# A change to a kernel

A Trainium2 kernel in Tile. Each change is traced through the code before it is run; then its result is given, and at the end why.

## The inputs

From the reference program:

~~~python
D_MODEL = 1024
BATCH = 1
SEQ = 1024
DEPTH = 1
DEC_BATCH = 8
DEC_SEQ = 1
PAST_LEN = 8192
PAGE_SIZE = 128
D_SSD = D_MODEL
SSD_HEADDIM = 64
H_SSD = D_SSD // SSD_HEADDIM
SSD_GROUPS = 2
SSD_STATE = 128
CONV_K = 4
CONV_DIM = D_SSD + 2 * SSD_GROUPS * SSD_STATE
SSD_CHUNK = 128
D_RWKV = D_MODEL
HD_RWKV = 64
H_RWKV = D_RWKV // HD_RWKV
W_RANK = 64
A_RANK = 64
G_RANK = 128
RWKV_PROJ = 3 * D_RWKV + W_RANK + A_RANK + G_RANK
RWKV_LN_EPS = 64e-5
D_IN = D_SSD + CONV_DIM + H_SSD + RWKV_PROJ + 2 * D_MODEL
N_MEM = 256
MEM_HEADS = 4
MEM_HD = D_MODEL // MEM_HEADS
N_KEYS = 128
N_EXPERTS = N_KEYS * N_KEYS
PEER_HEADS = 8
PEER_DKEY = 256
PEER_HALF = PEER_DKEY // 2
PEER_TOPK = 16
PEER_BLOCK = 128
NORM_EPS = 1e-6
kernel_name = 'hybrid_ssd_rwkv7_peer_decode_step'
~~~

The reference program's inputs, by name, type and shape:

~~~text
x_prompt: float32 [1, 1024, 1024]
x_sample: float32 [8, 1, 1024]
mem_prompt: float32 [1, 256, 1024]
state_ssm: float32 [1, 8, 16, 64, 128]
state_conv: float32 [1, 8, 3, 1536]
state_wkv: float32 [1, 8, 16, 64, 64]
state_shift: float32 [1, 8, 3328]
cache_mem_k: float32 [1, 8, 256, 4, 256]
cache_mem_v: float32 [1, 8, 256, 4, 256]
norm_mix_w: float32 [1, 1024]
w_in: float32 [1, 1024, 7952]
conv_w: float32 [1, 4, 1536]
conv_b: float32 [1, 1536]
dt_bias: float32 [1, 16]
a_log: float32 [1, 16]
d_skip: float32 [1, 16]
ssd_norm_w: float32 [1, 1024]
rwkv_mu: float32 [1, 3328]
rwkv_w0: float32 [1, 1024]
rwkv_w2: float32 [1, 64, 1024]
rwkv_a0: float32 [1, 1024]
rwkv_a2: float32 [1, 64, 1024]
rwkv_g2: float32 [1, 128, 1024]
rwkv_k_k: float32 [1, 1024]
rwkv_k_a: float32 [1, 1024]
rwkv_r_k: float32 [1, 16, 64]
rwkv_ln_w: float32 [1, 1024]
rwkv_ln_b: float32 [1, 1024]
w_out: float32 [1, 1024, 1024]
norm_mem_w: float32 [1, 1024]
mem_norm_w: float32 [1, 1024]
w_mk: float32 [1, 1024, 1024]
w_mv: float32 [1, 1024, 1024]
w_mq: float32 [1, 1024, 1024]
w_mo: float32 [1, 1024, 1024]
norm_ffn_w: float32 [1, 1024]
w_pq: float32 [1, 1024, 2048]
sub_keys: float32 [1, 8, 2, 128, 128]
expert_u: float32 [1, 16384, 1024]
expert_v: float32 [1, 16384, 1024]
norm_final_w: float32 [1024]
~~~

## The kernel

This version passes the check below. Parts that the changes do not touch are left out, as marked.

~~~python
import math
from contextlib import ExitStack
import concourse.bass as bass
from concourse import mybir
from concourse._compat import with_exitstack
F32 = mybir.dt.float32
F32R = mybir.dt.float32r
I32 = mybir.dt.int32
U32 = mybir.dt.uint32
BF = mybir.dt.bfloat16
AF = mybir.ActivationFunctionType
OP = mybir.AluOpType
AX = mybir.AxisListType
P = 128
D = 1024
NS = 8
GROUPS = ((0, 2), (2, 2), (4, 2), (6, 2))
TMAX = 256
Z0, XBC0, DT0, RW0, GS0, GR0 = 0, 1024, 2560, 2576, 5904, 6928
EC = math.exp(-0.5)
NCAND = 50
ROWS = ((0, 1, 16), (1, 1, 8), (2, 1, 5), (3, 1, 4), (4, 1, 3), (5, 3, 2), (8, 8, 1))
NQ3, NG4, NXA, NK1, NU, NUT, NVX, NVS, NW, NAC = 26, 6, 2, 5, 5, 4, 4, 6, 3, 1
NQ3B, NSC = 5, 3
TAIL_DOTS = ()
ORDER = 0
SATT = (0, 3)
MPOS = 2
SPLIT = (0,)
POOL_DOTS = (2, 6, 10, 14)
NEARLY = 0
VPOS = 16
LATE_SLOTS = ()
ACT_A = range(0, 32, 2)
POOL_B = range(0, 32)
PB = 16
GATHERED = ((0, 1), (0,), ())
PE_SLOTS = ()
def ap4(a, offset, dims):
    return bass.AP(tensor=a.tensor, offset=a.offset + offset, ap=dims)
@with_exitstack
def decode_layer(ctx, tc, I, O):
    nc = tc.nc
    kept = ctx.enter_context(tc.tile_pool(name="kept", bufs=1))
    we = ctx.enter_context(tc.tile_pool(name="we", bufs=1))
    fronts = ctx.enter_context(ExitStack())
    rows_of = fronts.enter_context(tc.tile_pool(name="rows_of", bufs=1))
    const = fronts.enter_context(tc.tile_pool(name="const", bufs=1))
    wk = fronts.enter_context(tc.tile_pool(name="wk", bufs=1))
    psp = ctx.enter_context(tc.tile_pool(name="psp", bufs=1, space=bass.MemoryType.PSUM))
    dr = ctx.enter_context(tc.tile_pool(name="dr", bufs=1, space=bass.MemoryType.DRAM))
    V, S, G, T = nc.vector, nc.scalar, nc.gpsimd, nc.tensor
    load = nc.sync.dma_start
    uid = [0]
    of_experts = {"xa", "acc", "ssm", "act", "cf", "idx", "gate", "dg", "dgs", "six", "sgt", "sact", "ssf"}
    pools = {tag: rows_of for tag in ("U", "q3b", "sc", "gsum")}
    def t(tag, shape, bufs, dt=F32):
        uid[0] += 1
        return (we if tag in of_experts else pools.get(tag, pools.get("wd", wk))).tile(shape, dt, tag=tag, name=f"{tag}_{uid[0]}", bufs=bufs)
    def n_u():
        return NUT if "wd" in pools else NU
    def rowt():
        return t("U", [P, D], n_u())
    def q3():
        return t("q3", [P, 2, TMAX], NQ3)
    def q3b():
        return t("q3b", [P, 2, TMAX], NQ3B)
    def qw():
        return t("qw", [P, 2, TMAX + NS], 4)
    def g4():
        return t("g4", [P, D], NG4)
    def k1():
        return t("k1", [P, 256], NK1)
    def f2():
        return t("f2", [P, 512], 4)
    def pst(tag, bufs):
        uid[0] += 1
        return psp.tile([P, 512], F32, tag=tag, name=f"{tag}_{uid[0]}", bufs=bufs)
    def pp():
        return pst("pp", 2)
    def tp():
        return pst("tp", 1)
    def pg():
        return pst("pg", 1)
    def pc():
        return pst("pc", 2)
    def pv():
        uid[0] += 1
        return psp.tile([P, D], F32, tag="pv", name=f"pv_{uid[0]}", bufs=1)
    def mm(out, a, b, first=True, last=True):
        T.matmul(out, a, b, start=first, stop=last)
    def copy(out, in_, scale=None, bias=None):
        if bias is not None:
            S.activation(out, in_, AF.Identity, scale=scale if scale is not None else 1.0, bias=bias)
        else:
            S.activation(out, in_, AF.Copy, scale=scale if scale is not None else 1.0)
    def gtt(out, a, b, op):
        G.tensor_tensor(out, a, b, op=op)
    ident = kept.tile([P, P], F32, name="ident")
    G.memset(ident, 0.0)
    G.affine_select(out=ident, in_=ident, compare_op=OP.not_equal, fill=1.0, base=0,
                    pattern=[[-1, P]], channel_multiplier=1)
    ones = kept.tile([P, P], F32, name="ones")
    G.memset(ones, 1.0)
    triu = const.tile([P, P], F32, name="triu")
    G.affine_select(out=triu, in_=ones, compare_op=OP.is_ge, fill=0.0, base=0,
                    pattern=[[1, P]], channel_multiplier=-1)
    maskg = const.tile([P, 2, 64], F32, name="maskg")
    for hf in range(2):
        sl = slice(hf * 64, hf * 64 + 64)
        G.affine_select(out=maskg[sl, 0, :], in_=ones[sl, :64], compare_op=OP.is_gt, fill=0.0, base=0,
                        pattern=[[1, 64]], channel_multiplier=-1)
        G.affine_select(out=maskg[sl, 1, :], in_=ones[sl, :64], compare_op=OP.is_ge, fill=0.0, base=0,
                        pattern=[[1, 64]], channel_multiplier=-1)
    rmask = const.tile([P, TMAX // 64, 64], F32, name="rmask")
    G.memset(rmask, 1.0)
    G.memset(rmask[:, :, 0:1], 0.0)
    sel4 = const.tile([P, 2, 32], F32, name="sel4")
# ... lines 119 to 122 left out
    sel4t = const.tile([P, 2, P], F32, name="sel4t")
# ... lines 124 to 128 left out
    blk8 = kept.tile([P, NS], F32, name="blk8")
    G.affine_select(out=blk8, in_=ones[:, :NS], compare_op=OP.is_ge, fill=0.0, base=0,
                    pattern=[[-16, NS]], channel_multiplier=1)
    G.affine_select(out=blk8, in_=blk8, compare_op=OP.is_ge, fill=0.0, base=15,
                    pattern=[[16, NS]], channel_multiplier=-1)
    iota = kept.tile([P, P], F32, name="iota")
    G.iota(iota, pattern=[[1, P]], base=0, channel_multiplier=0, allow_small_or_imprecise_dtypes=True)
    niota = kept.tile([P, P], F32, name="niota")
    copy(niota, iota, scale=-1.0)
    iota50 = iota[:, :NCAND]
    eps = kept.tile([P, 4], F32, name="eps")
    for i, e in enumerate((1e-6, 16e-6, 64e-5, 0.0)):
        G.memset(eps[:, i:i + 1], e)
    halfc = const.tile([P, 1], F32, name="halfc")
# ... lines 143 to 155 left out
    cols = const.tile([P, at + at2], F32, name="cols")
# ... lines 157 to 161 left out
    def col(name, i, n=1):
        return cols[:, spots[name] + i:spots[name] + i + n]
# ... lines 164 to 169 left out
    ka1 = const.tile([P, 8], F32, name="ka1")
    V.tensor_scalar(ka1, col("rwkv_k_a", 0, 8), -1.0, 1.0, op0=OP.mult, op1=OP.add)
    omu = const.tile([P, 26], F32, name="omu")
    V.tensor_scalar(omu, col("rwkv_mu", 0, 26), -1.0, 1.0, op0=OP.mult, op1=OP.add)
    def rowb(dst, name, off, n, parts=P):
        load(dst, ap4(I[name], off, [[0, parts], [1, n]]))
    dtb = const.tile([P, 16], F32, name="dtb")
    rowb(dtb, "dt_bias", 0, 16)
    alog = const.tile([P, 16], F32, name="alog")
# ... lines 179 to 181 left out
    dsk = const.tile([P, 16], F32, name="dsk")
    rowb(dsk, "d_skip", 0, 16)
    finw = kept.tile([8, P], F32, name="finw")
    load(finw, ap4(I["norm_final_w"], 0, [[P, 8], [1, P]]))
    wdt = const.tile([P, 8, 16], F32, name="wdt")
    w_in = I["w_in"][0]
    load(wdt, w_in[:, DT0:DT0 + 16].rearrange("(k p) c -> p k c", p=P))
    st = const.tile([P, D], F32, name="st")
    G.memset(st, 0.0)
    rst = const.tile([P, 8, 64], F32, name="rst")
    G.memset(rst, 0.0)
    TT = [const.tile([P, 8, 64], F32, name=f"TT_{i}") for i in range(2)]
# ... lines 194 to 196 left out
    halo = const.tile([P, 12, 3], F32, name="halo")
    G.memset(halo, 0.0)
    shl = const.tile([P, 26], F32, name="shl")
    G.memset(shl, 0.0)
    x2_d = dr.tile([SEQ_ALL, D], F32, name="x2_d")
    xb_d = dr.tile([SEQ_ALL, D], F32, name="xb_d")
    kt_d = dr.tile([2, P, 4, 256], F32, name="kt_d")
    v_d = dr.tile([2, P, D], F32, name="v_d")
    nd_d = [dr.tile([TMAX // 2, 32, 32], F32, name=f"nd_{i}") for i in range(2)]
    td_d = [dr.tile([TMAX // 2, 32, 32], F32, name=f"td_{i}") for i in range(2)]
    def rstd(ss, n, w, scale, e):
        S.activation(ss[:n, :w], ss[:n, :w], AF.Sqrt, scale=scale, bias=eps[:n, e:e + 1])
        V.reciprocal(ss[:n, :w], ss[:n, :w])
    def sumsq(x, n, ss, j=None):
        j = f2().bitcast(BF) if j is None else j
        S.activation(j[:n, :], x, AF.Square, accum_out=ss)
    def weights(w, c0, n=256, split=False):
        x = t("w", [P, 8, 256], NW)
        load(x[:, :, :n], w[:, c0:c0 + n].rearrange("(k p) c -> p k c", p=P))
        return parts(x) if split else x
    class Parts:
        def __init__(self, n):
            self.hi = [t("qw", [P, 2, TMAX + NS], 4, F32R) for _ in range(4)]
            self.lo = [t(tag, [P, D], bufs, F32R)[:, :3 * n].rearrange("p (k x) -> p k x", k=3)
                       for tag, bufs in (("U", n_u()), ("U", n_u()), ("xa", NXA))]
        def of(self, k, s):
            return self.hi[k // 2][:, k % 2, s], self.lo[k // 3][:, k % 3, s]
    def parts(wt):
        hi = [t("U", [P, D], n_u(), F32R).rearrange("p (k x) -> p k x", k=4) for _ in range(2)]
        lo = t("w", [P, 8, 256], NW, F32R)
        for i in range(2):
            k4 = slice(4 * i, 4 * i + 4)
            copy(hi[i], wt[:, k4, :])
            (V if i else G).tensor_tensor(lo[:, k4, :], wt[:, k4, :], hi[i].bitcast(F32), op=OP.subtract)
        return [(hi[k // 4][:, k % 4, :], lo[:, k, :]) for k in range(8)]
    def three(out, a, b, first, last):
        for i, (x, y) in enumerate(((a[0], b[0]), (a[0], b[1]), (a[1], b[0]))):
            mm(out, x, y, first and i == 0, last and i == 2)
    def to_cols(x, n, dst, t0, wname=None):
        for hf in range(2):
            p = tp()
            for j in range(4):
                c = hf * 4 + j
                T.transpose(p[:, j * P:j * P + n], x[:, c * P:(c + 1) * P], ident[:n, :n])
            for j2 in range(2):
                src = p.rearrange("p (j t) -> p j t", j=4)[:, 2 * j2:2 * j2 + 2, :n]
                if isinstance(dst, Parts):
                    for j in range(2):
                        k = hf * 4 + 2 * j2 + j
                        hi, lo = dst.of(k, slice(t0, t0 + n))
                        copy(hi, src[:, j], scale=col(wname, k))
                        V.scalar_tensor_tensor(lo, src[:, j], col(wname, k), hi.bitcast(F32),
                                               op0=OP.mult, op1=OP.subtract)
                    continue
                out = dst[hf * 2 + j2][:, :, t0:t0 + n]
                if wname:
                    for j in range(2):
                        copy(out[:, j], src[:, j], scale=col(wname, hf * 4 + 2 * j2 + j))
                else:
                    copy(out, src)
    def by_channel(wt, j, h, n, p):
        for k in range(8):
            if isinstance(h, Parts):
                three(p[:, :n], [x[:, j * P:(j + 1) * P] for x in wt[k]], h.of(k, slice(0, n)), k == 0, k == 7)
            else:
                mm(p[:, :n], wt[:, k, j * P:(j + 1) * P], h[k // 2][:, k % 2, :n], k == 0, k == 7)
    def by_token(wt, h, t0, n, p, nw=256):
        for k in range(8):
            if isinstance(h, Parts):
                three(p[:n, :nw], h.of(k, slice(t0, t0 + n)), wt[k], k == 0, k == 7)
            else:
                mm(p[:n, :nw], h[k // 2][:, k % 2, t0:t0 + n], wt[:, k, :nw], k == 0, k == 7)
    kt2_d = dr.tile([2, P, 8, P], F32, name="kt2_d")
    def memory():
        def cols4(dst, x, b):
            p = pv()
            for c in range(8):
                T.transpose(p[:, c * P:(c + 1) * P], x[:, c * P:(c + 1) * P], ident)
            for c in range(8):
                copy(dst[c // 4][:, c % 4, b * P:(b + 1) * P], p[:, c * P:(c + 1) * P], scale=col("mem_norm_w", c))
        def weights4(name, c0):
            w = [t("xa", [P, D], NXA).rearrange("p (k c) -> p k c", k=4) for _ in range(2)]
            for i in range(2):
                load(w[i], I[name][0, i * 512:(i + 1) * 512, c0:c0 + 256].rearrange("(k p) c -> p k c", p=P))
            return w
        mt = [rowt().rearrange("p (k x) -> p k x", k=4) for _ in range(2)]
        ss = t("ssm", [P, 2], 1)
        for b in range(2):
            x = rowt()
            load(x, I["mem_prompt"][0, b * P:(b + 1) * P, :])
            j = t("acc", [P, D], NAC)
            S.activation(j, x, AF.Square, accum_out=ss[:, b:b + 1])
            rstd(ss[:, b:b + 1], P, 1, 1.0 / D, 0)
            copy(x, x, scale=ss[:, b:b + 1])
            cols4(mt, x, b)
        kt = [rowt().rearrange("p (c m) -> p c m", c=4) for _ in range(2)]
        for i in range(4):
            w = weights4("w_mk", i * 256)
            p = pv()
            for j in range(2):
                for k in range(8):
                    mm(p[:, j * 512:j * 512 + 256], w[k // 4][:, k % 4, j * P:(j + 1) * P], mt[k // 4][:, k % 4, :],
                       k == 0, k == 7)
            copy(kt[i // 2][:, (i % 2) * 2:(i % 2) * 2 + 2, :], p.rearrange("p (j x) -> p j x", j=2)[:, :, 0:256])
        for i in range(2):
            load(kt_d[i], kt[i])
        for b in range(2):
            k = t("acc", [P, D], NAC)
            p = pv()
            for c in range(8):
                T.transpose(p[:, c * P:(c + 1) * P], kt[c // 4][:, c % 4, b * P:(b + 1) * P], ident)
            copy(k, p)
            load(O["mem_k_prompt"][0, 0, b * P:(b + 1) * P].rearrange("m h d -> m (h d)"), k)
        vt = [rowt() for _ in range(2)]
        for i in range(4):
            w = weights4("w_mv", i * 256)
            p = pv()
            for b in range(2):
                for k in range(8):
                    mm(p[:, b * 512:b * 512 + 256], mt[k // 4][:, k % 4, b * P:(b + 1) * P], w[k // 4][:, k % 4, :],
                       k == 0, k == 7)
            for b in range(2):
                copy(vt[b][:, i * 256:(i + 1) * 256], p[:, b * 512:b * 512 + 256])
        for b in range(2):
            load(v_d[b], vt[b])
            load(O["mem_v_prompt"][0, 0, b * P:(b + 1) * P].rearrange("m h d -> m (h d)"), vt[b])
    smp = {"raw": const.tile([P, 38, NS], F32, name="sraw"), "dt": const.tile([NS, 2, 16], F32, name="sdt"),
           "gl": const.tile([P, NS], F32, name="sgl"),
           "q": const.tile([P, 8, NS], F32, name="sqT"), "o": const.tile([P, 8, NS], F32, name="soT"),
           "sc": dr.tile([NS, 8, 256], F32, name="sc_d"), "x1": dr.tile([NS, D], F32, name="x1_d"),
           "ys": dr.tile([NS, D], F32, name="ys_d"), "yr": dr.tile([NS, D], F32, name="yr_d")}
    class Best:
        def __init__(self, n, nh):
            self.n, self.nh = n, nh
            x = q3b().rearrange("p j x -> p (j x)")
            self.s, self.i, self.f = (x[:, i * P:i * P + nh * 32].rearrange("p (h c k) -> p h c k", h=nh, c=2)
                                      for i in range(3))
            self.i = self.i.bitcast(U32)
            self.tops, self.posu = (x[:, 384 + i * 64:384 + i * 64 + nh * 16].rearrange("p (h k) -> p h k", h=nh)
                                    for i in range(2))
            self.posu = self.posu.bitcast(U32)
            self.posf, self.idf = (x[:, P + i * 64:P + i * 64 + nh * 16].rearrange("p (h k) -> p h k", h=nh)
                                   for i in range(2))
        def top16(self, x, v, i):
            V.max(v[:, 0:8], x)
            V.max_index(i[:, 0:8], v[:, 0:8], x)
            V.match_replace(x, v[:, 0:8], x, -3.0e38)
            V.max(v[:, 8:16], x)
            V.max_index(i[:, 8:16], v[:, 8:16], x)
        def add(self, sc, h):
            for j in range(2):
                self.top16(sc[:self.n, j * P:(j + 1) * P], self.s[:self.n, h, j, :], self.i[:self.n, h, j, :])
        def pairs(self, idx, gate):
            n, nh, s_, fi, tops, posf, idf = self.n, self.nh, self.s, self.f, self.tops, self.posf, self.idf
# ... lines 351 to 355 left out
            for i0, m, j in ROWS:
                for dst, src in ((cs, s_), (ci, fi)):
                    V.tensor_tensor(dst[:n, :, off:off + m * j].rearrange("p h (a c) -> p h a c", a=m),
                                    src[:n, :, 0, i0:i0 + m].unsqueeze(3).to_broadcast([n, nh, m, j]),
                                    src[:n, :, 1, None, 0:j].to_broadcast([n, nh, m, j]), op=OP.add)
                off += m * j
            for h in range(nh):
# ... lines 363 to 371 left out
            V.tensor_copy(idx[:n], idf[:n])
            V.tensor_tensor(gate[:n], tops[:n], tops[:n, :, 0:1].to_broadcast([n, nh, 16]), op=OP.subtract)
            S.activation(gate[:n], gate[:n], AF.Exp)
            gs = t("gsum", [P, 4], 2)
# ... lines 376 to 378 left out
    def front(gi):
        b0, nb = GROUPS[gi]
        sa, sm, sc_ = gi == 0, gi == 1, gi == 2
        TP = nb * P
        TT_ = TP + (NS if sa else 0)
# ... lines 384 to 388 left out
        def src_x(i):
            return I["x_prompt"][0, (b0 + i) * P:(b0 + i + 1) * P, :] if i < nb else I["x_sample"][:, 0, :]
        ss = t("ss", [P, 4], 4)
        for i, (t0, n) in enumerate(blocks):
# ... lines 393 to 398 left out
        for i, (t0, n) in enumerate(blocks):
# ... lines 400 to 404 left out
        def aside_satt(n):
            for _ in range(n if sc_ else 0):
                next(satt)
# ... lines 408 to 424 left out
        for b, (t0, n) in enumerate(blocks if sa else blocks[:nb]):
# ... lines 426 to 471 left out
                def cw(k):
                    return col("conv_w", k * 12 + ct)
# ... lines 474 to 492 left out
        def ch(ct, t0, n):
            return xb[ct // 2][:, ct % 2, t0:t0 + n]
# ... lines 495 to 512 left out
            def hb(a, n=8):
                return a.unsqueeze(2).to_broadcast([P, n, 64])
            def h3(a):
                return a.rearrange("p (h c) -> p h c", c=64)
# ... lines 517 to 581 left out
        if sm:
# ... lines 583 to 585 left out
            for g in range(2):
                s5 = slice(g * 512, g * 512 + 512)
                V.scalar_tensor_tensor(mg[nb][:NS, s5], mg[nb][:NS, s5], ss[:NS, 0:1], ssdw[g][:NS, :],
                                       op0=OP.mult, op1=OP.mult)
        def mix(wt, ct0, dst):
            for j in range(2):
                ct = ct0 + j
                p = pp()
                by_channel(wt, j, hT, TT_, p)
                copy(dst[:, j, :TP], p[:, :TP], scale=omu[:, ct:ct + 1])
                if sa:
                    copy(smp["raw"][:, 12 + ct, :], p[:, TP:TT_])
                copy(shl[:, ct:ct + 1], p[:, TP - 1:TP])
                V.scalar_tensor_tensor(dst[:, j, 1:TP], p[:, 0:TP - 1], col("rwkv_mu", ct), dst[:, j, 1:TP],
                                       op0=OP.mult, op1=OP.add)
            V.tensor_tensor(dst[:, :, 0], dst[:, :, 0], sm_[:, ct0:ct0 + 2], op=OP.add)
        lor = q3()
        wt = weights(w_in, RW0 + 3072, split=sa)
# ... lines 604 to 612 left out
        LT, BK = [], []
        def c4(x):
            return x[:, :, :TP].rearrange("p j (c x) -> p j c x", x=64)
# ... lines 616 to 630 left out
        for q in range(4):
# ... lines 632 to 649 left out
            for j in range(2):
# ... lines 651 to 653 left out
                V.scalar_tensor_tensor(kk[:, j, :TP], k_[:, j, :TP], col("rwkv_k_k", ct), p[:, :TP],
                                       op0=OP.mult, op1=OP.mult)
                kf = f2()
                copy(kf[:, :TP], ta[:, j, :TP], scale=col("rwkv_k_a", ct), bias=ka1[:, ct:ct + 1])
                V.tensor_tensor(k_[:, j, :TP], k_[:, j, :TP], kf[:, :TP], op=OP.mult)
# ... lines 659 to 681 left out
            for j in range(2):
# ... lines 683 to 687 left out
                for s in range(2):
# ... lines 689 to 692 left out
                    V.tensor_tensor(bk[sl, :, o:o + 64], c4(k_)[sl, j], c4(cum)[sl, j], op=OP.mult)
                LT.append(l)
                BK.append(bk)
            for b in range(nb):
                p = tp()
                for c in range(2):
                    for j in range(2):
                        l, bk = LT[2 * q + j], BK[2 * q + j]
                        for s in range(2):
                            sl = slice(s * 64, s * 64 + 64)
                            x = (c * 2 + j) * 64
                            mm(p[sl, x:x + 64], l[sl, 2 * b + c, 0:64], bk[sl, 2 * b + c, 64 - 64 * s:128 - 64 * s])
                nt = f2()
                copy(nt[:, :256], p[:, :256])
                n3 = nt[:, :256].rearrange("p (c j i) -> p c j i", c=2, j=2)
# ... lines 708 to 715 left out
        stt = sf.rearrange("p (a c) -> p a c", a=32)
        tmp = f2()
        load(sn[:npart], ndg[:npart])
        G.memset(sf[:npart], 0.0)
# ... lines 720 to 727 left out
        for i in range(4):
            wt = weights(w_in, GS0 + i * 256, split=sa)
            s2 = slice(i * 256, i * 256 + 256)
            for b, (t0, n) in enumerate(body):
                p = pp()
                by_token(wt, hT, t0, n, p)
                th = f2()
                S.activation(th[:n, :256], p[:n, :256], AF.Tanh, scale=0.5)
                V.scalar_tensor_tensor(mg[b][:n, s2], th[:n, :256], 1.0, mg[b][:n, s2], op0=OP.add, op1=OP.mult)
        gg = [[q3().rearrange("p j x -> p (j x)") for _ in range(2)] for _ in range(nb)]
        for q in range(4):
            qs = slice(q * 256, q * 256 + 256)
            g2 = k1()
            load(g2, I["rwkv_g2"][0, :, qs])
            wt = weights(w_in, GR0 + q * 256, split=sa)
            for b, (t0, n) in enumerate(body):
                p = pp()
                by_token(wt, hT, t0, n, p)
                th = f2()
                S.activation(th[:n, :256], p[:n, :256], AF.Tanh, scale=0.5)
                p2 = pc()
# ... lines 749 to 752 left out
                else:
                    mm(p2[:n, :256], smp["gl"], g2)
                    V.scalar_tensor_tensor(th[:n, :256], th[:n, :256], 1.0, p2[:n, :256], op0=OP.add, op1=OP.mult)
                    gy = f2()
                    load(gy[:n, :256], smp["yr"][:, qs])
                    V.tensor_tensor(gy[:n, :256], th[:n, :256], gy[:n, :256], op=OP.mult)
                    V.tensor_tensor(mg[nb][:n, qs], mg[nb][:n, qs], gy[:n, :256], op=OP.add)
        if gi == 0 and MPOS == 0:
            memory()
            keys()
        lnw = []
        for hh in range(2):
            x = g4()
            rowb(x[:, 0:512], "rwkv_ln_w", hh * 512, 512)
            rowb(x[:, 512:1024], "rwkv_ln_b", hh * 512, 512)
            lnw.append(x)
        def scan(b):
            yq = [q3().rearrange("p j x -> p (j x)") for _ in range(2)]
            for c in range(2):
                ch_ = 2 * b + c
                cr = slice(c * 64, c * 64 + 64)
                sls = [slice(s * 64, s * 64 + 64) for s in range(2)]
                tx = t("tx", [64, 1536], 1)
                t32 = tx[0:32, 0:D].rearrange("p (f s a j) -> p f s a j", f=2, s=2, a=8)
                tr = tx[32:64, 0:D].rearrange("p (f s a j) -> p f s a j", f=2, s=2, a=8)
                n21 = tx[0:32, D:1536].rearrange("p (s a j) -> p s a j", s=2, a=8)
                wsb = tx[32:64, D:1536].rearrange("p (s a j) -> p s a j", s=2, a=8)
                for hf in range(2):
                    r0 = hf * nch * 16 + ch_ * 16
                    load(t32[:, hf].rearrange("p s a j -> p (s a) j"), tdg[r0:r0 + 16].rearrange("x t j -> t x j"))
                V.transpose(tx[32:64, 0:D], tx[0:32, 0:D])
                tt = TT[ch_ % 2]
                for s in range(2):
                    copy(tt[s * 64:s * 64 + 32, :, 0:32], tr[:, 0, s])
                    copy(tt[s * 64 + 32:s * 64 + 64, :, 32:64], tr[:, 1, s])
                km = f2().rearrange("p (a x) -> p a x", a=8)
                E = [[q3().rearrange("p j (a x) -> p (j a) x", x=P) for _ in range(2)] for _ in range(2)]
                for g in range(2):
                    g4_ = slice(4 * g, 4 * g + 4)
                    for s, sl in enumerate(sls):
# ... lines 793 to 796 left out
                        b_ = 64 - 64 * s
                        copy(n21[:, s, g4_], p4[b_:b_ + 32, :, 0, 32:64])
                        V.tensor_tensor(E[s][g][:, :, 64:128], p4[:, :, 1, :],
                                        maskg[:, 1, None, :].to_broadcast([P, 4, 64]), op=OP.mult)
# ... lines 801 to 809 left out
                for s in range(2):
                    for a in range(8):
                        x = (s * 8 + a) * 32
                        mm(p[0:32, x:x + 32], n21[:, s, a, :], t32[:, 0, s, a, :])
                copy(wsb, p[0:32, :].rearrange("p (s a j) -> p s a j", s=2, a=8))
                p = tp()
                for s in range(2):
                    for a in range(8):
                        mm(p[s * 64:s * 64 + 32, a * 32:a * 32 + 32], wsb[:, s, a, :], tr[:, 1, s, a, :])
                for s in range(2):
                    sl = slice(s * 64, s * 64 + 32)
                    copy(tt[sl, :, 32:64], p[sl, :256].rearrange("p (a j) -> p a j", a=8))
                uv = g4().rearrange("p (s x) -> p s x", s=2)
                def by_parity(x):
                    return x.rearrange("p (a s v) -> p s a v", s=2, v=64)
# ... lines 825 to 829 left out
                for a in range(8):
                    ac = slice(a * 64, a * 64 + 64)
                    for s, sl in enumerate(sls):
                        mm(px[sl, ac], LT[a][sl, ch_, 0:64], rst[sl, a, :], True, False)
                        mm(px[sl, ac], km[sl, a, :], uv[sl, s, ac], False, True)
                x = f2()
                copy(x, px)
                pu = pc()
# ... lines 838 to 861 left out
            for hh in range(2):
# ... lines 863 to 865 left out
                V.tensor_scalar(m_, m_, -1.0 / 64, None, op0=OP.mult)
                sq = f2()
                for h in range(8):
                    hs = slice(h * 64, h * 64 + 64)
# ... lines 870 to 885 left out
        def final_states():
            for i in range(2):
                p = tp()
                for j in range(4):
                    T.transpose(p[0:64, j * P:(j + 1) * P], rst[:, 4 * i + j, :], ident)
                o = f2()
                copy(o[0:64, :], p[0:64, :])
                load(O["wkv_prompt"][0, 0, 8 * i:8 * i + 8].rearrange("h v k -> v h k"),
                     o[0:64, :].rearrange("p (h k) -> p h k", h=8))
            p = tp()
            T.transpose(p[:26, :P], shl, ident)
            o = f2()
            copy(o[:26, :P], p[:26, :P])
            load(ap4(O["shift_prompt"], 0, [[P, 26], [1, P]]), o[:26, :P])
        def rest(bl):
            nl = len(bl)
            TP = nl * P
            TT_ = TP + (NS if sm else 0)
            mg_ = [mg[b] for b in bl] + mg[nb:]
            body = [(i * P, P) for i in range(nl)] + ([(TP, NS)] if sm else [])
            def project(w, src, smp_src=None):
                for i in range(4):
                    wt = weights(w, i * 256)
                    s2 = slice(i * 256, i * 256 + 256)
                    for b, (t0, n) in enumerate(body):
                        p = pp()
                        if b == nl and smp_src:
                            by_token(wt, smp_src, 0, n, p)
                        else:
                            by_token(wt, src, t0, n, p)
                        V.tensor_tensor(mg_[b][:n, s2], p[:n, :256], mg_[b][:n, s2], op=OP.add)
# ... lines 917 to 922 left out
            def norm(scale_cb):
                ss = t("ss", [P, 4], 4)
                for i, (t0, n) in enumerate(body):
                    sumsq(mg_[i][:n, :], n, ss[:n, i:i + 1])
                rstd(ss, P, nl, 1.0 / D, 0)
                if len(body) > nl:
                    rstd(ss[:, nl:], NS, 1, 1.0 / D, 0)
                for i, (t0, n) in enumerate(body):
                    scale_cb(i, t0, n, ss[:n, i:i + 1])
            h2 = [qw() for _ in range(4)]
            def mem_norm(i, t0, n, r):
                x = g4()
                copy(x[:n, :], mg_[i][:n, :], scale=r)
                to_cols(x[:n, :], n, h2, t0, "norm_mem_w")
# ... lines 937 to 953 left out
            TT_ = TP + (NS if sc_ else 0)
# ... lines 955 to 1012 left out
            def ffn_norm(i, t0, n, r):
                load(x2_d[row0[i]:row0[i] + n, :], mg_[i][:n, :])
                x = g4()
                V.scalar_tensor_tensor(x[:n, :], mg_[i][:n, :], r, ffnw[:n, :], op0=OP.mult, op1=OP.mult)
                load(xb_d[row0[i]:row0[i] + n, :], x[:n, :])
                to_cols(x[:n, :], n, xbT, t0)
# ... lines 1019 to 1075 left out
    def b8(x, off, n):
        return ap4(x, off, [[0, NS], [n, 16], [1, n]])
    def sample_recurrences():
        def xa():
            return t("acc", [P, D], NAC)
        def sp():
            return pv()[:, 0:512]
        def bc(x):
            return x.unsqueeze(2).to_broadcast([P, x.shape[1], NS])
        raw = smp["raw"]
        A, B = (t("xa", [P, D], NXA) for _ in range(2))
# ... lines 1087 to 1090 left out
        lo = A[:, 896:912].rearrange("p (c b) -> p c b", b=NS)
# ... lines 1092 to 1097 left out
        src = I["state_conv"][0].rearrange("b i (c k) -> (b i c) k", k=P)
        for i in range(3):
            load(r[:96, i * P:(i + 1) * P], src[i * 96:(i + 1) * 96, :])
        src = I["state_shift"][0].rearrange("b (c k) -> (b c) k", k=P)
# ... lines 1102 to 1116 left out
        V.scalar_tensor_tensor(xc8, th, 1.0, acc, op0=OP.add, op1=OP.mult)
        sx = dr.tile([NS, 1536], F32, name="sx_d")
        sd = dr.tile([2, NS, 16], F32, name="sd_d")
        sy = smp["ys"]
        for c0 in (0, 4, 8):
# ... lines 1122 to 1161 left out
        load(sy.rearrange("b (h p) -> b h p", p=64), y)
        V.tensor_tensor(tmp, shs, raw[:, 12:38], op=OP.subtract)
        V.tensor_tensor(tmp, tmp, bc(col("rwkv_mu", 0, 26)), op=OP.mult)
        V.tensor_tensor(rws, raw[:, 12:38], tmp, op=OP.add)
        S.activation(lo[0:64, 0], rws[0:64, 24], AF.Tanh)
        copy(lo[64:128, 0], rws[64:128, 24])
        S.activation(smp["gl"], rws[:, 25], AF.Tanh, scale=0.5)
        V.tensor_scalar(smp["gl"], smp["gl"], 1.0, 0.25, op0=OP.add, op1=OP.mult)
# ... lines 1170 to 1172 left out
        for i, (w, name) in enumerate(((w1, "rwkv_w0"), (w2, "rwkv_a0"))):
            p = sp()
            sl = slice(i * 64, i * 64 + 64)
            for c in range(8):
                mm(p[:, c * NS:c * NS + NS], lora[sl, c * P:(c + 1) * P], lo[sl, 0, :])
            V.tensor_scalar(w, p[:, 0:64].rearrange("p (c b) -> p c b", b=NS), 0.5, None, op0=OP.mult)
            V.tensor_tensor(w, w, bc(col(name, 0, 8)), op=OP.add)
# ... lines 1180 to 1197 left out
        V.tensor_tensor(w1, w1, bc(ka1), op=OP.add)
# ... lines 1199 to 1201 left out
        sr = dr.tile([6, NS, D], F32, name="sr_d")
# ... lines 1203 to 1226 left out
            def kb(x):
                return x[:, None, :].to_broadcast([P, 16, 64])
            def vb(x):
                return x.unsqueeze(2).to_broadcast([P, 16, 64])
# ... lines 1231 to 1243 left out
        V.tensor_reduce(m_, y, axis=AX.X, op=OP.add)
        V.tensor_scalar(m_, m_, 1.0 / 64, None, op0=OP.mult)
        V.tensor_scalar(y, y, m_, None, op0=OP.subtract)
        V.tensor_tensor(j, y, y, op=OP.mult)
        V.tensor_reduce(q_, j, axis=AX.X, op=OP.add)
# ... lines 1249 to 1251 left out
        V.tensor_tensor(j, r_, k_, op=OP.mult)
        V.tensor_tensor(j, j, pr[:, 0, :], op=OP.mult)
        V.tensor_reduce(bo, j, axis=AX.X, op=OP.add)
        V.scalar_tensor_tensor(y, v_, bo, y, op0=OP.mult, op1=OP.add)
# ... lines 1256 to 1267 left out
        for i in range(2):
            for c in range(13):
                load(O["shift_sample"][0, :, (i * 13 + c) * P:(i * 13 + c + 1) * P],
                     o[c * 8:c * 8 + 8, (i + 1) * P:(i + 2) * P])
    def sample_attention():
        qs = g4()
        for i in range(2):
            p = tp()
            for c in range(4):
                T.matmul(p[:NS, c * P:(c + 1) * P], smp["q"][:, 4 * i + c, :], ident, start=True, stop=True)
            copy(qs[:NS, i * 512:i * 512 + 512], p[:NS, :])
        def rows(name, b):
            x = t("w", [P, 8, 256], NW).rearrange("p a b -> p (a b)").rearrange("p (m d) -> p m d", m=2)
            load(x, I[name][0, b].rearrange("(m p) h d -> p m (h d)", p=P))
            return x
        sc = t("sat", [P, 2, NS, 4], 1)
        for b in range(NS):
            k = rows("cache_mem_k", b)
            qb = [pc() for _ in range(2)]
            for i in range(2):
                mm(qb[i], ident[:NS, b:b + 1].to_broadcast([NS, P]), qs[:NS, i * 512:i * 512 + 512])
            for m in range(2):
                for h in range(4):
                    s2 = slice(h * 256, h * 256 + 256)
                    dot(k[:, m, s2], qb[h // 2][:, h % 2 * 256:h % 2 * 256 + 256], sc[:, m, b, h:h + 1])
            yield
        pr = k1()
        p = tp()
        for m in range(2):
            T.transpose(p[:32, m * P:(m + 1) * P], sc[:, m].rearrange("p b h -> p (b h)"), ident)
        sx = t("sx2", [P, 2], 1)
        V.tensor_reduce(sx[:32, 0:1], p[:32, :256], axis=AX.X, op=OP.max)
        V.tensor_scalar(sx[:32, 0:1], sx[:32, 0:1], -1.0 / 16, None, op0=OP.mult)
        S.activation(pr[:32, :256], p[:32, :256], AF.Exp, scale=1.0 / 16, bias=sx[:32, 0:1], accum_out=sx[:32, 1:2])
        V.reciprocal(sx[:32, 1:2], sx[:32, 1:2])
        V.tensor_scalar(pr[:32, :256], pr[:32, :256], sx[:32, 1:2], None, op0=OP.mult)
        p = tp()
        for m in range(2):
            T.transpose(p[:, m * 32:m * 32 + 32], pr[:32, m * P:(m + 1) * P], ident[:32, :32])
        prm = [g4()[:, :640].rearrange("p (b i c) -> p b i c", b=NS, i=2) for _ in range(2)]
        for m in range(2):
            G.memset(prm[m], 0.0)
            for b in range(NS):
                copy(prm[m][:, b, :, b::32], p[:, m * 32 + 4 * b:m * 32 + 4 * b + 4].rearrange("p (i h) -> p i h", i=2))
        po = [pc() for _ in range(2)]
        for b in range(NS):
            x = rows("cache_mem_v", b)
            for m in range(2):
                for i in range(2):
                    mm(po[i][:40, :], prm[m][:, b, i, :], x[:, m, i * 512:i * 512 + 512], b == 0 and m == 0,
                       b == NS - 1 and m == 1)
            yield
        so = qs
        for i in range(2):
            for h in range(2):
                copy(so[:NS, i * 512 + h * 256:i * 512 + h * 256 + 256], po[i][h * 32:h * 32 + NS, h * 256:h * 256 + 256])
        p = tp()
        for d in range(8):
            T.transpose(p[:, d * NS:(d + 1) * NS], so[:NS, d * P:(d + 1) * P], ident[:NS, :NS])
        copy(smp["o"], p[:, :64].rearrange("p (d b) -> p d b", d=8))
        while True:
            yield
    U_tab, V_tab = I["expert_u"][0], I["expert_v"][0]
    def gather(dst, table, idx):
        G.indirect_dma_start(out=dst, out_offset=None, in_=table,
                             in_offset=bass.IndirectOffsetOnAxis(ap=idx, axis=0))
    def dot(u, x, out):
        V.tensor_tensor_reduce(out=u, in0=u, in1=x, scale=1.0, scalar=0.0, op0=OP.mult, op1=OP.add, accum_out=out)
    def finish(y, n, dst):
        ss = t("ssf", [P, 1], 2)
        sumsq(y[:n, :], n, ss[:n, :], rowt())
        rstd(ss, n, 1, 1.0 / D, 0)
        p = pv()
        for i in range(8):
            mm(p[:, i * P:(i + 1) * P], ident[:8, i:i + 1].to_broadcast([8, P]), finw)
        V.scalar_tensor_tensor(y[:n, :], y[:n, :], ss[:n, 0:1], p[:n, :], op0=OP.mult, op1=OP.mult)
        load(dst, y[:n, :])
    def start(choice):
        r0, n, idx, gate = choice
        x = t("xa", [P, D], NXA)
        load(x, xb_d[r0:r0 + P, :])
        return dict(x=x, act=t("act", [P, P], 2), cf=t("cf", [P, P], 6), r0=r0, idx=idx,
                    ix=idx.rearrange("p h k -> p (h k)"), gt=gate.rearrange("p h k -> p (h k)"))
    def u_step(z, k):
        u = rowt()
        gather(u, U_tab, z["ix"][:, k:k + 1])
        if k % PB in (TAIL_DOTS if "wd" in pools else POOL_DOTS):
            gtt(u, u, z["x"], OP.mult)
            S.activation(u, u, AF.Copy, accum_out=z["act"][:, k:k + 1])
        else:
            dot(u, z["x"], z["act"][:, k:k + 1])
        if k % PB == PB - 1:
            s = slice(k - PB + 1, k + 1)
            S.activation(z["cf"][:, s], z["act"][:, s], AF.Gelu)
            V.tensor_tensor(z["cf"][:, s], z["cf"][:, s], z["gt"][:, s], op=OP.mult)
    def v_step(z, k, slots=PE_SLOTS):
        if k == 0:
            if slots:
                z["pv"] = pv()
            z["acc"] = t("acc", [P, D], NAC)
            load(z["acc"], x2_d[z["r0"]:z["r0"] + P, :])
        v = rowt()
# ... lines 1370 to 1383 left out
    def experts(chosen, v=()):
        state = []
        steps = [(i, k) for i in range(len(chosen)) for k in range(P)]
        for n in range(len(steps) + PB):
            if n < len(steps):
                i, k = steps[n]
                if k == 0:
                    state.append(start(chosen[i]))
                u_step(state[i], k)
            if n >= PB and steps[n - PB][0] in v:
                i, k = steps[n - PB]
                v_step(state[i], k)
        return state
    def spread(blocks):
        cmat = t("cmat", [P, P, 2 * P], 1)
        for b, z in enumerate(blocks):
            parts, ii = (t("vs", [P, 512], NVS) for _ in range(2))
            parts = parts[:, 0:384].rearrange("p (i k) -> p i k", i=3)
            ix = z["idx"].rearrange("p h k -> p (h k)")
            hi, lo = (ii[:, i * P:(i + 1) * P].bitcast(I32) for i in range(2))
            V.tensor_scalar(hi, ix, 7, None, op0=OP.arith_shift_right)
            V.tensor_scalar(lo, ix, P - 1, None, op0=OP.bitwise_and)
            V.tensor_copy(parts[:, 0, :], hi)
            V.tensor_copy(parts[:, 1, :], lo)
            p = tp()
            for i, x in enumerate((parts[:, 0, :], parts[:, 1, :], z["cf"])):
# ... lines 1410 to 1413 left out
            for t0 in range(0, P, 4):
                ra, rb = (t("vs", [P, 512], NVS).rearrange("p (a x) -> p a x", a=4) for _ in range(2))
                if t0 // 4 in ACT_A:
                    for a in range(4):
# ... lines 1418 to 1469 left out
    def sample_choice():
        sc = k1()
# ... lines 1472 to 1479 left out
        for x, y, dt in ((pi, ix, I32), (pf, gt, F32)):
            d = dr.tile([64, 16], dt, name=f"sch_{dt.name if hasattr(dt, 'name') else dt}")
# ... lines 1482 to 1493 left out
        V.tensor_tensor(act, act, gt, op=OP.mult)
# ... lines 1495 to 1506 left out
    def keys():
        for i in range(2):
            x = rowt()
            load(x.rearrange("p (x d) -> p x d", x=8),
                 I["sub_keys"][0].rearrange("h c k d -> k (h c) d")[:, i * 8:i * 8 + 8, :])
            p = pv()
            for c in range(8):
                T.transpose(p[:, c * P:(c + 1) * P], x[:, c * P:(c + 1) * P], ident)
            o = t("acc", [P, D], NAC)
            copy(o, p)
            load(kt2_d[i], o.rearrange("p (x k) -> p x k", x=8))
    def prompts(chosen):
        return [c for c in chosen if c[1] == P]
    def samples(chosen):
        for c in chosen:
            if c[1] < P:
                sample_experts(*c)
# ... lines 1524 to 1538 left out
    rows_late = ctx.enter_context(tc.tile_pool(name="rows_late", bufs=1))
    for tag in ("U", "Vx", "cs"):
        pools[tag] = rows_late
    pools["wd"] = ctx.enter_context(tc.tile_pool(name="wd", bufs=1))
# ... lines 1543 to 1548 left out
SEQ_ALL = 1024 + NS
_INS = ['x_prompt', 'x_sample', 'mem_prompt', 'state_ssm', 'state_conv', 'state_wkv', 'state_shift', 'cache_mem_k',
# ... lines 1551 to 1554 left out
_OUTS = [('y_prompt', (1, 1024, 1024)), ('y_sample', (8, 1, 1024)), ('ssm_prompt', (1, 1, 16, 64, 128)),
# ... lines 1556 to 1559 left out
def kernel(**inputs):
# ... lines 1561 to 1566 left out
    for name in _INS:
        a = _np.ascontiguousarray(inputs[name])
        arrays[f"in_{name}_dram"] = a
        ins[name] = nc.dram_tensor(f"in_{name}_dram", a.shape, mybir.dt.from_np(a.dtype), kind="ExternalInput").ap()
    for i, (name, shape) in enumerate(_OUTS):
        outs[name] = nc.dram_tensor(f"out_{i}_dram", shape, F32, kind="ExternalOutput").ap()
# ... lines 1573 to 1577 left out
~~~

## The check

Each version is built for the chip and then run in the instruction-level simulator with its race detector on. The run must end, and the outputs must be finite and agree with the reference within bounds. A version can fail by a data race, a semaphore race, a deadlock, NaN or inf, wrong values, a read of memory that it has not written, or a refusal by the build. The simulator fills memory that was never written with NaN and refuses most reads of bytes that still belong to an earlier tile. Tile gives a tile its slot at its first write; tiles of one tag take their slots in the order in which the code first writes them, while other ready work may be reordered; a deadlock over slots is found when the kernel is built.

## Change 1, to the kernel above

~~~diff
--- before.py
+++ after.py
@@ -20,14 +20,14 @@
 EC = math.exp(-0.5)
 NCAND = 50
 ROWS = ((0, 1, 16), (1, 1, 8), (2, 1, 5), (3, 1, 4), (4, 1, 3), (5, 3, 2), (8, 8, 1))
-NQ3, NG4, NXA, NK1, NU, NUT, NVX, NVS, NW, NAC = 26, 6, 2, 5, 5, 4, 4, 6, 3, 1
+NQ3, NG4, NXA, NK1, NU, NUT, NVX, NVS, NW, NAC = 26, 6, 2, 5, 7, 4, 4, 6, 5, 1
 NQ3B, NSC = 5, 3
 TAIL_DOTS = ()
 ORDER = 0
 SATT = (0, 3)
 MPOS = 2
 SPLIT = (0,)
-POOL_DOTS = (2, 6, 10, 14)
+POOL_DOTS = ()
 NEARLY = 0
 VPOS = 16
 LATE_SLOTS = ()
@@ -211,9 +211,18 @@
         j = f2().bitcast(BF) if j is None else j
         S.activation(j[:n, :], x, AF.Square, accum_out=ss)
     def weights(w, c0, n=256, split=False):
-        x = t("w", [P, 8, 256], NW)
-        load(x[:, :, :n], w[:, c0:c0 + n].rearrange("(k p) c -> p k c", p=P))
+        x = Weights(F32R if split else F32)
+        for i in range(2):
+            src = w[i * 512:(i + 1) * 512, c0:c0 + n].rearrange("(k p) c -> p k c", p=P)
+            load(x.half[i][:, :, :n], src.bitcast(F32R) if split else src)
         return parts(x) if split else x
+    def wtile(dt=F32):
+        return t("w", [P, 4, 256], NW, dt)
+    class Weights:
+        def __init__(self, dt=F32):
+            self.half = [wtile(dt) for _ in range(2)]
+        def of(self, k, s):
+            return self.half[k // 4][:, k % 4, s]
     class Parts:
         def __init__(self, n):
             self.hi = [t("qw", [P, 2, TMAX + NS], 4, F32R) for _ in range(4)]
@@ -222,13 +231,13 @@
         def of(self, k, s):
             return self.hi[k // 2][:, k % 2, s], self.lo[k // 3][:, k % 3, s]
     def parts(wt):
-        hi = [t("U", [P, D], n_u(), F32R).rearrange("p (k x) -> p k x", k=4) for _ in range(2)]
-        lo = t("w", [P, 8, 256], NW, F32R)
+        hi = []
         for i in range(2):
-            k4 = slice(4 * i, 4 * i + 4)
-            copy(hi[i], wt[:, k4, :])
-            (V if i else G).tensor_tensor(lo[:, k4, :], wt[:, k4, :], hi[i].bitcast(F32), op=OP.subtract)
-        return [(hi[k // 4][:, k % 4, :], lo[:, k, :]) for k in range(8)]
+            hi.append(t("U", [P, D], n_u(), F32R).rearrange("p (k x) -> p k x", k=4))
+            w = wt.half[i].bitcast(F32)
+            copy(hi[i], w)
+            V.tensor_tensor(wt.half[i], w, hi[i].bitcast(F32), op=OP.subtract)
+        return [(hi[k // 4][:, k % 4, :], wt.half[k // 4][:, k % 4, :]) for k in range(8)]
     def three(out, a, b, first, last):
         for i, (x, y) in enumerate(((a[0], b[0]), (a[0], b[1]), (a[1], b[0]))):
             mm(out, x, y, first and i == 0, last and i == 2)
@@ -259,13 +268,13 @@
             if isinstance(h, Parts):
                 three(p[:, :n], [x[:, j * P:(j + 1) * P] for x in wt[k]], h.of(k, slice(0, n)), k == 0, k == 7)
             else:
-                mm(p[:, :n], wt[:, k, j * P:(j + 1) * P], h[k // 2][:, k % 2, :n], k == 0, k == 7)
+                mm(p[:, :n], wt.of(k, slice(j * P, (j + 1) * P)), h[k // 2][:, k % 2, :n], k == 0, k == 7)
     def by_token(wt, h, t0, n, p, nw=256):
         for k in range(8):
             if isinstance(h, Parts):
                 three(p[:n, :nw], h.of(k, slice(t0, t0 + n)), wt[k], k == 0, k == 7)
             else:
-                mm(p[:n, :nw], h[k // 2][:, k % 2, t0:t0 + n], wt[:, k, :nw], k == 0, k == 7)
+                mm(p[:n, :nw], h[k // 2][:, k % 2, t0:t0 + n], wt.of(k, slice(0, nw)), k == 0, k == 7)
     kt2_d = dr.tile([2, P, 8, P], F32, name="kt2_d")
     def memory():
         def cols4(dst, x, b):
@@ -772,11 +781,12 @@
                 ch_ = 2 * b + c
                 cr = slice(c * 64, c * 64 + 64)
                 sls = [slice(s * 64, s * 64 + 64) for s in range(2)]
-                tx = t("tx", [64, 1536], 1)
+                tx = t("tx", [64, D], 1)
+                tw = f2()
                 t32 = tx[0:32, 0:D].rearrange("p (f s a j) -> p f s a j", f=2, s=2, a=8)
                 tr = tx[32:64, 0:D].rearrange("p (f s a j) -> p f s a j", f=2, s=2, a=8)
-                n21 = tx[0:32, D:1536].rearrange("p (s a j) -> p s a j", s=2, a=8)
-                wsb = tx[32:64, D:1536].rearrange("p (s a j) -> p s a j", s=2, a=8)
+                n21 = tw[0:32].rearrange("p (s a j) -> p s a j", s=2, a=8)
+                wsb = tw[32:64].rearrange("p (s a j) -> p s a j", s=2, a=8)
                 for hf in range(2):
                     r0 = hf * nch * 16 + ch_ * 16
                     load(t32[:, hf].rearrange("p s a j -> p (s a) j"), tdg[r0:r0 + 16].rearrange("x t j -> t x j"))
@@ -1277,8 +1287,9 @@
                 T.matmul(p[:NS, c * P:(c + 1) * P], smp["q"][:, 4 * i + c, :], ident, start=True, stop=True)
             copy(qs[:NS, i * 512:i * 512 + 512], p[:NS, :])
         def rows(name, b):
-            x = t("w", [P, 8, 256], NW).rearrange("p a b -> p (a b)").rearrange("p (m d) -> p m d", m=2)
-            load(x, I[name][0, b].rearrange("(m p) h d -> p m (h d)", p=P))
+            x = [wtile().rearrange("p a b -> p (a b)") for _ in range(2)]
+            for m in range(2):
+                load(x[m], I[name][0, b, m * P:(m + 1) * P].rearrange("p h d -> p (h d)"))
             return x
         sc = t("sat", [P, 2, NS, 4], 1)
         for b in range(NS):
@@ -1289,7 +1300,7 @@
             for m in range(2):
                 for h in range(4):
                     s2 = slice(h * 256, h * 256 + 256)
-                    dot(k[:, m, s2], qb[h // 2][:, h % 2 * 256:h % 2 * 256 + 256], sc[:, m, b, h:h + 1])
+                    dot(k[m][:, s2], qb[h // 2][:, h % 2 * 256:h % 2 * 256 + 256], sc[:, m, b, h:h + 1])
             yield
         pr = k1()
         p = tp()
@@ -1314,7 +1325,7 @@
             x = rows("cache_mem_v", b)
             for m in range(2):
                 for i in range(2):
-                    mm(po[i][:40, :], prm[m][:, b, i, :], x[:, m, i * 512:i * 512 + 512], b == 0 and m == 0,
+                    mm(po[i][:40, :], prm[m][:, b, i, :], x[m][:, i * 512:i * 512 + 512], b == 0 and m == 0,
                        b == NS - 1 and m == 1)
             yield
         so = qs
~~~

### Trace

1. The hunks, in order.
 - Constants: `NU` goes 5→7 (tag U, 4 KiB a slot) and `NW` 3→5. `POOL_DOTS` becomes empty.
 - `weights`: one [P,8,256] tile becomes two [P,4,256] tiles of tag w. With `split` they have dtype F32R, and each is filled by its own DMA.
 - `parts`: hi stays in tag U. The low part overwrites the loaded half, and both subtractions run on Vector.
 - `by_channel` and `by_token`: the plain branch calls `wt.of`.
 - `scan`: `tx` shrinks to 1024 columns. `n21` and `wsb` move to `tw`, an f2 tile.
 - `sample_attention`: `rows` returns two half tiles, and its two consumers index `k[m]` and `x[m]`.

2. Space. Tag w was 3×8 = 24 KiB and is now 5×4 = 20 KiB. Tag U rises from 20 to 28 KiB. `tx` falls from 6 to 4 KiB. The net is +2 KiB while the front pools are open. The total cannot be formed from the printed lines. In the late pools `n_u()` gives `NUT` = 4, which is unchanged.

3. Indexing of the halves. For i=0, `w[0:512, c0:c0+n]` has row k*128+p with k in 0..3. For i=1 the rows are 512..1023, which is k = 4..7. `of(k, s)` picks `half[k // 4][:, k % 4, s]`: k=0 gives half 0 row 0, k=3 gives half 0 row 3, k=4 gives half 1 row 0, and k=7 gives half 1 row 3. This equals the old `wt[:, k, ...]`. The printed split calls use n = 256, so `parts` reads no unwritten columns there.

4. In-place low part. `copy(hi[i], w)` reads the half and writes hi. Then `V.tensor_tensor(wt.half[i], w, hi[i].bitcast(F32), op=OP.subtract)` reads the half and writes it at the same addresses with the same pattern. Could the overwrite pass the ScalarE read? Both go through the same tile, and Tile records the write-after-read. Within the Vector instruction each element is read before its own result is written, and `tensor_tensor` has no 2-port mode that splits one source. The values are w−hi as before, so this closes. Both hi and the half are written as F32R before `three` multiplies them.

5. Slots of tag w. A split call now takes 2 of 5 slots where it took 2 of 3 (load and lo). The next split call takes slots 3 and 4; a third takes slot 5 and then slot 1, freed by the first call's matmuls, which come earlier in the code. `rows` takes two at a time and its consumers follow before `yield`. In the printed loops the old holder's readers do not depend on the new load, so no cycle is seen. How many weights the left-out front lines hold together is not printed.

6. Slots of tag U. `Parts` holds two and each `parts` holds two. With 7 slots, two consecutive `parts` results fit beside `Parts` with one slot free. The old count was 5. The allocation of hi[1] after the first copy only changes when the tile object is made, and the order of first writes stays hi[0], hi[1].

7. `scan`. `V.transpose(tx[32:64, 0:D], tx[0:32, 0:D])` touches only the 1024 columns that remain. `n21 = tw[0:32]` has 512 columns = 2·8·32, exact, and `wsb = tw[32:64]` is the same. The matmul `mm(p[0:32, x:x + 32], n21[:, s, a, :], t32[:, 0, s, a, :])` has both operands at partition 0. The `wsb` and `tr` pair has both at partition 32. `n21` is written by the copies for g=0,1 and s=0,1, covering all 8 a and both s before it is read. `wsb` is written whole by its copy.

8. Does `tw` starve f2, which has 4 slots? `tw` lives until the `wsb` matmuls. Printed beside it is `km`, which makes two. `x = f2()` comes after the last `wsb` read. Lines 793–796 and 801–809 are left out, so any further f2 use there is not judged. The printed lines leave two slots spare.

9. `rows`. `I[name][0, b, m * P:(m + 1) * P]` is [128, 4, 256], flattened to [128, 1024] and loaded into `x[m]` of 1024 columns. The old view held token m*128+p at [p, m], so the values match. The dots use `k[m][:, s2]` against a PSUM operand, one PSUM input each, which is legal. The dot overwrites `k[m]` with its product at s2 only, and h runs over disjoint columns.

10. `POOL_DOTS = ()`. `k % PB in ()` is false, so each step runs `dot(u, z["x"], z["act"][:, k:k + 1])`. Columns k=0, 64 and 127 of `act` are all written before Gelu at k%16 = 15. This closes.

11. The new DMA operand. `load` is `nc.sync.dma_start`, the hardware descriptor path. With `sa` true (gi=0) `split` is true, so `Weights(F32R)` makes F32R destinations and the line runs `load(x.half[i][:, :, :n], src.bitcast(F32R) if split else src)`. Are the two dtypes equal to the DMA? By name they are. But the Trainium skill's page on DMA bandwidth and descriptors says that a float32r source is read as float32, so a float32r destination always counts as a cast. It says that casting is available only to DMAs issued from GpSimd, and that this is enforced at build time. The source bitcast therefore does not remove the mismatch. The pair is float32 into float32r, on the Sync queue.

12. Is there an earlier example that would make this legal? The old `weights` loaded into a default F32 tile and only `copy` and `tensor_tensor` wrote F32R tiles. `Parts` is likewise written by `copy` and `scalar_tensor_tensor`. No printed load in the kernel before the change has an F32R destination, so this operand form is new. It is reached at the first split weight load of front 0; `wt = weights(w_in, RW0 + 3072, split=sa)` is a printed instance. It does not depend on schedule.

13. Weighing. The indexing, in-place subtraction, scan buffers, attention halves and dots all close on printed lines. The slot counts show no cycle in print, and the 2 KiB growth is unresolved but small. The one fault is the F32R destination on a Sync DMA, which the cited rule refuses while the kernel is built, before anything else can be met. What could overturn it is the builder treating the two matching float32r views as a plain copy. The forecast is a refusal by the build.

Verdict before the run: the build refuses it (chance of passing: 35 in 100).

### Result

The version was refused by the build.

~~~text
ValueError: only gpsimd can initiate dmas that cast (dtypes that differ, or float32r to float32r), but attempted to cast in_=AP(tensor=DRamTensorHandle(name='in_w_in_dram', shape=VecI64([1, 1024, 7952]), dtype=dt.float32r, base_partition=0, manual_sbuf_range=None, manual_base_name=None, donated_from=None), offset=0, ap=[[7952, 128], [1017856, 4], [1, 256]], const_val=None, runtime_checks=(), dep_tracking_offset=None) to out=AP(tensor=Tile(name='w_27_305', shape=VecI64([128, 4, 256]), dtype=dt.float32r, base_partition=0, manual_sbuf_range=None, manual_base_name=None, donated_from=None), offset=0, ap=[[1024, 128], [256, 4], [1, 256]], const_val=None, runtime_checks=(), dep_tracking_offset=None)
  line 1585, in kernel: decode_layer(tc, ins, outs)
  line 1536, in decode_layer: chosen = front(0)
  line 418, in front: wt = weights(w_in, Z0 + i * 256, split=sa)
  line 217, in weights: load(x.half[i][:, :, :n], src.bitcast(F32R) if split else src)
~~~

## Trying a fix

Step 11 found this fault: `w_27_305` is a split half, and both sides of its Sync DMA are float32r, which the message counts as a cast. The repair must move plain F32 words; the destination is therefore viewed as F32, keeping the unrounded weights that `parts` subtracts from.

~~~diff
--- before.py
+++ after.py
@@ -215,5 +215,6 @@
         for i in range(2):
             src = w[i * 512:(i + 1) * 512, c0:c0 + n].rearrange("(k p) c -> p k c", p=P)
-            load(x.half[i][:, :, :n], src.bitcast(F32R) if split else src)
+            dst = x.half[i][:, :, :n]
+            load(dst.bitcast(F32) if split else dst, src)
         return parts(x) if split else x
     def wtile(dt=F32):
~~~

Both sides of every weight load become F32, so Sync has nothing to cast. `parts` already reads each half as F32 and overwrites it as F32R before `three` multiplies it. The risks are a build check that objects to an F32 write in a tile later read as F32R, the net 2 KiB of space, and slot orders in left-out lines. None is shown by a printed line, so a pass is likelier. Chance of passing: 77 in 100.

The patched version was refused by the build.

~~~text
DOES NOT COMPILE: [INTERNAL_ERROR] [NCC_INLA001] Unhandled exception with message: === BIR verification failed ===
Reason: Instruction output is consumed by FP32r matmult I-317 but is not rounded to FP32r
Instruction: I-307
Opcode: DMACopy
Instruction Source: (DMACopy: I-307)Source Kernel "kernel:"File "kernel.py",line 218
Output index: 0
Argument AP:
Access Pattern: [[1024,128],[256,4],[1,256]]
Offset: 0
Memory Location: {w_27_305}@SB<0,141024>(128x4096)#Internal DebugInfo: <w_27_305||[128, 4, 256]>
[cut]
~~~

### A second try, on top of the first

The first try closed the cast refusal; its patch fell short. Now the output of `DMACopy` `I-307` from line 218, the load into `w_27_305`, is refused: it is consumed by the FP32r matmult `I-317` and is not rounded. The tile's `[128, 4, 256]` is one split half. The in-place subtraction in `parts` later rounds these bytes, but the message names the tile's earlier writer as well. The message is cut after the location and stack lines. The cause is the change's reuse of the loaded half as low part. A repair has to supply a tile written only as F32R, as the old `lo` was. A half-size F32R tile of tag w does so for each half; loads become plain F32 again. A rounding load would lose the low part.

~~~diff
--- before.py
+++ after.py
@@ -212,9 +212,8 @@
         S.activation(j[:n, :], x, AF.Square, accum_out=ss)
     def weights(w, c0, n=256, split=False):
-        x = Weights(F32R if split else F32)
+        x = Weights()
         for i in range(2):
             src = w[i * 512:(i + 1) * 512, c0:c0 + n].rearrange("(k p) c -> p k c", p=P)
-            dst = x.half[i][:, :, :n]
-            load(dst.bitcast(F32) if split else dst, src)
+            load(x.half[i][:, :, :n], src)
         return parts(x) if split else x
     def wtile(dt=F32):
@@ -233,11 +232,11 @@
             return self.hi[k // 2][:, k % 2, s], self.lo[k // 3][:, k % 3, s]
     def parts(wt):
-        hi = []
+        hi, lo = [], []
         for i in range(2):
             hi.append(t("U", [P, D], n_u(), F32R).rearrange("p (k x) -> p k x", k=4))
-            w = wt.half[i].bitcast(F32)
-            copy(hi[i], w)
-            V.tensor_tensor(wt.half[i], w, hi[i].bitcast(F32), op=OP.subtract)
-        return [(hi[k // 4][:, k % 4, :], wt.half[k // 4][:, k % 4, :]) for k in range(8)]
+            lo.append(wtile(F32R))
+            copy(hi[i], wt.half[i])
+            V.tensor_tensor(lo[i], wt.half[i], hi[i].bitcast(F32), op=OP.subtract)
+        return [(hi[k // 4][:, k % 4, :], lo[k // 4][:, k % 4, :]) for k in range(8)]
     def three(out, a, b, first, last):
         for i, (x, y) in enumerate(((a[0], b[0]), (a[0], b[1]), (a[1], b[0]))):
~~~

The F32R operands of `three` then come only from `copy` and Vector writes, as before the change. A split call takes four of the five w slots. The next call's loads take the fifth slot and one that a subtraction frees; its last low part waits for the first call's matmuls, which come earlier. No space is added beyond the 2 KiB. Left-out lines that hold two results together are the remaining risk. Chance of passing: 86 in 100.

The patched version passed the check.

The pass confirms that F32 loads and separate F32R low parts build and run cleanly; the patched version was not run on a chip. It cures the fault, giving up the in-place low part, so a split call needs more w slots. "its last low part waits" is false: the slot of that call's first half is free by then. "as before the change" is false: `(V if i else G)` put half 0 on GpSimd.

## Why change 1 failed

One build rule refused the change, and a second refused its first repair. The first stands in the message and on the Trainium skill's DMA page: a load into float32r is a cast whatever view its source has, and only GpSimd may issue a cast. The bitcast in `weights` makes the two names equal and leaves the cast.

The second showed once the load was plain F32. The build refuses the unrounded output of this F32 load into a tile that a float32r matmul consumes, although here the subtraction in `parts` overwrites the same bytes with F32R before the matmul reads them. So a half that an F32 DMA fills cannot also hold the low part.

Before the change both rules were kept by separate tiles: the load filled a default F32 tile, and `hi` and `lo` were F32R tiles written by compute instructions alone. The patch restores that separation and keeps the two half loads.

On a chip. The build refuses this version, so no program exists and nothing reaches a chip.

The trace in hindsight. Step 11 decided it, and step 12 supports it: the printed kernel before the change has no load with an F32R destination. The result settles the doubt in step 13 whether matching float32r views count as a plain copy.

Step 4 judged the in-place low part by order and values. It did not ask which writers the build accepts for a tile that a float32r matmul reads. The first try shows that with an F32 load this form is refused, so the reuse of the half could not stay beside a Sync load.

Steps 5 and 8 rested partly on left-out lines. The patched version keeps the constants, the `tw` tile and the halved `rows`, so the space and the f2 slots hold there. Its split call uses two w tiles for the loads and two for the low parts, so the slot pattern of step 5 was not run for split calls.

To carry over. When a change gives a DMA a float32r destination, check the issuing engine: such a load is a cast even from a float32r view, and the build allows it only from GpSimd. From any other engine load a kernel input as plain F32, and into a tile that no float32r matmul reads.
